# A change to a kernel

A Trainium2 kernel in raw Bass for eight cores. Each change is traced through the code before it is run; then its result is given, and at the end why.

## The inputs

From the reference program:

~~~python
D_MODEL = 1024
BATCH = 4
SEQ = 4096
DEPTH = 1
DEC_BATCH = 128
DEC_SEQ = 4
PAST_LEN = 16384
D_MIX = D_MODEL
D_ATTN = D_MIX // 2
D_GMLP = D_MIX - D_ATTN
HEAD_DIM = 64
N_HEADS = D_ATTN // HEAD_DIM
N_KV = 2
GQA = N_HEADS // N_KV
WINDOW = 128
ROPE_THETA = 10000.0
CHUNK = 128
G_DIM = 64
G_HEADS = D_GMLP // G_DIM
D_FF = 2816
EPS = 1e-6
Q_W = N_HEADS * HEAD_DIM
KV_W = N_KV * HEAD_DIM
D_IN = Q_W + 2 * KV_W + 2 * D_GMLP
def setup_inputs(seed: int = 0) -> dict:
    key = jax.random.key(seed)
    ks = jax.random.split(key, 24)
    f32 = jnp.float32
    w_buf = min(WINDOW, PAST_LEN)
    def nrm(k, shape, scale):
        return jax.random.normal(k, shape, f32) * scale
    def gain(k, shape):
        return 1.0 + 0.02 * jax.random.normal(k, shape, f32)
    return {
        "x_prompt": nrm(ks[0], (BATCH, SEQ, D_MODEL), 1.0),
        "x_sample": nrm(ks[1], (DEC_BATCH, DEC_SEQ, D_MODEL), 1.0),
        "cache_k_win": nrm(ks[2], (DEPTH, DEC_BATCH, w_buf, N_KV, HEAD_DIM), 1.0),
        "cache_v_win": nrm(ks[3], (DEPTH, DEC_BATCH, w_buf, N_KV, HEAD_DIM), 1.0),
        "norm_ffn1": gain(ks[4], (DEPTH, D_MODEL)),
        "ffn1_gate": nrm(ks[5], (DEPTH, D_MODEL, D_FF), D_MODEL ** -0.5),
        "ffn1_up": nrm(ks[6], (DEPTH, D_MODEL, D_FF), D_MODEL ** -0.5),
        "ffn1_down": nrm(ks[7], (DEPTH, D_FF, D_MODEL), D_FF ** -0.5),
        "norm_mix": gain(ks[8], (DEPTH, D_MODEL)),
        "w_in": nrm(ks[9], (DEPTH, D_MODEL, D_IN), D_MODEL ** -0.5),
        "attn_sinks": nrm(ks[10], (DEPTH, N_HEADS), 0.5),
        "gmlp_v_norm": gain(ks[11], (DEPTH, D_GMLP)),
        "gmlp_w_s": nrm(ks[12], (DEPTH, G_HEADS, CHUNK, CHUNK), CHUNK ** -0.5),
        "gmlp_b_s": gain(ks[13], (DEPTH, G_HEADS, CHUNK)),
        "norm_attn_out": gain(ks[14], (DEPTH, D_ATTN)),
        "norm_gmlp_out": gain(ks[15], (DEPTH, D_GMLP)),
        "w_out": nrm(ks[16], (DEPTH, D_MIX, D_MODEL), D_MIX ** -0.5),
        "norm_ffn2": gain(ks[17], (DEPTH, D_MODEL)),
        "ffn2_gate": nrm(ks[18], (DEPTH, D_MODEL, D_FF), D_MODEL ** -0.5),
        "ffn2_up": nrm(ks[19], (DEPTH, D_MODEL, D_FF), D_MODEL ** -0.5),
        "ffn2_down": nrm(ks[20], (DEPTH, D_FF, D_MODEL), D_FF ** -0.5),
        "norm_final": gain(ks[21], (D_MODEL,)),
    }
~~~

## The kernel

This version passes the check below. Parts that the changes do not touch are left out, as marked.

~~~python
# ... lines 1 to 4 stand in the diff
import concourse.mybir as mybir
from concourse.bass_utils import run_bass_kernel_spmd
F32 = mybir.dt.float32
BF16 = mybir.dt.bfloat16
AF = mybir.ActivationFunctionType
ALU = mybir.AluOpType
P = 128
NTILES = 18
LAST = NTILES - 1
GT = 6
TOK = GT * P
NX = 12
TS = 384
DM = 1024
# ... lines 19 to 24 left out
EPS = 1e-6
GELU_C0 = 0.7978845608028654
GELU_SQ = 0.044715 ** 0.5
Z_OFF = {"q": 0, "kv": 512, "u": 768, "gv": 1280}
# ... lines 29 to 38 left out
def slot_tiles(s):
    if s == 0:
        return list(range(2 * GT))
    return list(range(1, GT)) if SLOTS[s] == (1, 0) else list(range(GT))
# ... lines 43 to 49 left out
def tile_no(s, j):
    return GT * SLOTS[s][1] + j
def row_no(s, j):
    return GT + j if s == STAGED else tile_no(s, j) % NX
# ... lines 54 to 80 left out
def base(gt):
    return FIRST[MIX_SLOT[gt // GT]] + MIX_DELAY[gt // GT] + MIX_STEP * (gt % GT)
def stages(u):
    return [(gt, u - base(gt)) for gt in range(NTILES) if -2 <= u - base(gt) <= 20]
def make_preps():
    at, no = {}, {}
    for s in range(len(SLOTS)):
        tiles = slot_tiles(s)
        for i, j in enumerate(tiles):
            no[s, j] = len(no)
            if s == 0 and j >= GT:
# ... lines 92 to 100 left out
    return at, no
PREP_AT, PREP_NO = make_preps()
# ... lines 103 to 105 left out
FIN_AT = {}
for _u, _x in enumerate(UNITS):
    if _x[0] == "dn" and SLOTS[_x[1]][0] == 1 and _x[2] == 1 and _x[4] == 1:
        FIN_AT[_u] = (_x[1], _x[3])
FIN_NO = {k: i for i, k in enumerate(FIN_AT.values())}
# ... lines 111 to 121 left out
def preps(u):
    return PREPS_BY_UNIT.get(u, [])
def late(gt):
    return 3 if gt == LAST else 0
def make_ring():
    number, free = {}, []
    def take(kind, key, sem, count):
        number[kind, key] = len(free)
        free.append((sem, count))
    def take_prep(s, j):
        take("t", (s, j), "v_hT", PREP_NO[s, j] + 1)
    for j in range(3):
        take_prep(0, j)
    for u in range(NU):
        x = UNITS[u]
        if u == 1:
# ... lines 138 to 143 stand in the diff
            take("g", n, "v_gs", n + 1)
            take("u", n, "v_hid", n + 1)
        else:
            d = DN_NO[x[1:]]
            take("d", d, "v_dres", d + 1)
        for s, j in preps(u):
            take_prep(s, j)
    return number, free
RING_NO, RING_FREE = make_ring()
def make_squares():
    no = {}
    for j in range(GT):
        no["prep", 0, j] = len(no)
    for u in range(-1, NU + TAIL):
# ... lines 158 to 164 stand in the diff
            if st == 8 and gt > 0:
                no["gv", gt] = len(no)
            if st == 13 and gt > 0:
                no["yg", gt] = len(no)
            if st == 14 + late(gt) and gt > 0:
                no["ya", gt] = len(no)
    return no
SQ_NO = make_squares()
# ... lines 173 to 183 stand in the diff
    nc = bass.Bass("TRN2", target_bir_lowering=False)
    es = contextlib.ExitStack()
    def din(name, shape, dt=F32):
        return nc.dram_tensor(name, list(shape), dt, kind="ExternalInput").ap()
    def dout(name, shape, dt=F32):
        return nc.dram_tensor(name, list(shape), dt, kind="ExternalOutput").ap()
    def sb(name, shape, dt):
        return es.enter_context(nc.sbuf_tensor(name, list(shape), dt))
    xin = din("xin", [NTILES, P, DM])
# ... lines 193 to 201 left out
    wout_d = din("wout", [KC, P, DM])
    gfin_d = din("gfin", [P, DM])
# ... lines 204 to 214 left out
    aside_d = nc.dram_tensor("aside", [2 * GT, P, DM], F32, kind="Internal").ap()
    scr_d = nc.dram_tensor("scr", [P, 6176], BF16, kind="Internal").ap()
    yout = dout("yout", [NTILES - 1, P, DM])
# ... lines 218 to 223 left out
    xres = sb("xres", [P, NX, DM], F32)
# ... lines 225 to 230 left out
    xsp = [sb(f"xsp{i}", [P, DM], BF16) for i in range(2)]
    xsm = sb("xsm", [P, DM], BF16)
    hTm = sb("hTm", [P, KC, 128], BF16)
    junk = sb("junk", [P, DM], BF16)
    mhalf = sb("mhalf", [P, 1], F32)
    stat = sb("stat", [P, 32], F32)
    gfin = sb("gfins", [P, DM], F32)
# ... lines 238 to 259 left out
    ya = sb("ya", [P, 512], F32)
# ... lines 261 to 263 left out
    yg = sb("yg", [P, 512], F32)
# ... lines 265 to 267 left out
    S = {n: es.enter_context(nc.semaphore(n)) for n in SEM_NAMES}
    d_x = [es.enter_context(nc.semaphore(f"d_x{i}")) for i in range(NX)]
# ... lines 270 to 292 left out
    def w_out(kc, a, b):
        return wreg[:, 14336 + kc * DM + a: 14336 + kc * DM + b]
# ... lines 295 to 309 left out
    def pe_program(e):
        def ring_bank(kind, key):
            a = RING_NO[kind, key]
            if a >= 3:
                sem, count = RING_FREE[a - 3]
                e.wait_ge(S[sem], count)
            return a % 3
        def norm_transpose(s, j):
            n = PREP_NO[s, j]
            b = ring_bank("t", (s, j))
            e.wait_ge(S["v_xsp"], n + 1)
            for kc in range(KC):
                i = e.transpose(bank_bf(b)[:, kc * 128:(kc + 1) * 128], xsp[n % 2][:, kc * 128:(kc + 1) * 128], identb)
            i.then_inc(S["pe_nt"], 1)
        def gate_up(s, c, si):
# ... lines 325 to 328 left out
            if c == 0:
                e.wait_ge(S["v_hT"], PREP_NO[s, (st + w - 1) // P] + 1)
# ... lines 331 to 353 left out
        def mix_transpose(gt):
            e.wait_ge(S["a_xsm"], gt + 1)
            if gt == 0:
                e.wait_ge(S["a_ktc"], CACHE_PARTS)
            if gt >= 1:
                e.wait_ge(S["a_kT"], gt)
            if gt >= 2:
                e.wait_ge(S["a_qT"], gt - 1)
                if gt % GT == 0:
# ... lines 363 to 367 left out
            i.then_inc(S["pe_ntm"], 1)
# ... lines 369 to 373 left out
        def q_proj(gt):
            e.wait_ge(S["v_hTm"], gt + 1)
            e.wait_ge(S["d_win"], 128)
            if gt >= 2:
                e.wait_ge(S["v_u"], gt - 1)
            project(4, "q", 512, "pe_q")
        def kv_proj(gt):
            e.wait_ge(S["v_hTm"], gt + 1)
# ... lines 382 to 384 left out
            if gt == 1:
                e.wait_ge(S["v_ropeR"], 1)
            if gt >= 2:
                e.wait_ge(S["v_gv"], gt - 1)
            project(5, "kv", 256, "pe_kv")
        def u_proj(gt):
            e.wait_ge(S["v_ropeR"], gt + 1)
            project(4, "u", 512, "pe_uz")
        def gv_proj(gt):
            e.wait_ge(S["v_ropeR"], gt + 1)
            e.wait_ge(S["a_vaug"], gt + 1)
            project(5, "gv", 512, "pe_gv")
        def qk_transpose(gt):
            e.wait_ge(S["v_kdup"], gt + 1)
            e.wait_ge(S["v_hTm"], gt + 1)
            if gt >= 1:
                e.wait_ge(S["v_qkr"], gt)
            if gt >= 2:
                e.wait_ge(S["v_yg1"], gt - 1)
            for j in (range(4, 6) if gt == 0 else range(6)):
                i = e.transpose(bank_bf(3)[:, j * 128:(j + 1) * 128], qkr[:, j * 128:(j + 1) * 128], identb)
            i.then_inc(S["pe_qkT"], 1)
        def scores(gt, blk):
            ks = kT[(gt - 1 + blk) % 2]
            e.wait_ge(S["a_kT"], gt + 1)
            e.wait_ge(S["a_qT"], gt)
            for par in range(2):
                if blk == 0 and gt >= 2:
                    e.wait_ge(S["v_x2"], gt - 1)
                if blk == 1:
                    e.wait_ge(S["a_exp"], 4 * (gt - 1) + par + 1)
# ... lines 416 to 420 left out
                i.then_inc(S["pe_sc"], 1)
        def attend(gt):
            e.wait_ge(S["p_mask"], 4 * gt)
            e.wait_ge(S["a_vaug"], gt + 1)
            for g in range(2):
# ... lines 426 to 432 left out
                i.then_inc(S["pe_pv"], 1)
        def sample_scores(gt, part):
            if part == 0:
                e.wait_ge(S["a_kT"], gt + 1)
                e.wait_ge(S["a_qT"], gt)
# ... lines 438 to 452 left out
        def sample_attend(gt, part):
            if part == 0:
                e.wait_ge(S["v_smask"], 4)
                e.wait_ge(S["d_ldv"], 16)
                e.wait_ge(S["a_vaug"], gt + 1)
                e.wait_ge(S["v_u"], gt)
# ... lines 459 to 469 left out
        def sample_transpose(gt):
            e.wait_ge(S["a_soT"], 1)
            e.wait_ge(S["a_sexp"], 4)
            for g in range(2):
                for hh in range(4):
                    i = e.transpose(ps[0:64, 6 + g, hh * 65:(hh + 1) * 65],
                                    ya[0:65, (4 * g + hh) * 64:(4 * g + hh + 1) * 64], identf[0:65, 0:65])
                i.then_inc(S["pe_pv"], 1)
        def gmlp(gt):
            e.wait_ge(S["v_gvn"], gt)
            if gt % GT < GT - 1:
                e.wait_ge(S["v_hTm"], gt + 2)
# ... lines 482 to 491 left out
            i.then_inc(S["pe_gm"], 1)
        def c_transpose(gt):
            e.wait_ge(S["v_yan"], gt)
            e.wait_ge(S["a_ygn"], gt)
            if gt % GT < GT - 1:
                e.wait_ge(S["a_kT"], gt + 2)
                e.wait_ge(S["a_qT"], gt + 1)
# ... lines 499 to 502 left out
        def out_proj(gt):
            e.wait_ge(S["v_cT"], gt)
            e.wait_ge(S["d_wout"], 128)
            e.wait_ge(S["v_ya"], 2 * gt)
# ... lines 507 to 511 left out
        def keep_busy(n):
            for _ in range(n):
                e.matmul(bank(7), lhsT=identb, rhs=masks[:, 1:5, :], start=True, stop=True)
        def mix_step(gt, st):
# ... lines 516 to 529 left out
            elif st == 15 + late(gt):
                c_transpose(gt)
            elif st == 16 + late(gt):
# ... lines 533 to 552 left out
                i.then_inc(S["pe_bs"], 1)
            if u == SETUP_C + 3:
                e.wait_ge(S["a_bsamp"], 1)
                e.matmul(ps[0:64, 5, :], lhsT=rep[:, :], rhs=bsamp, start=True, stop=True).then_inc(S["pe_ws"], 1)
        def cache_transpose(k):
            e.wait_ge(S["v_ckb"], k + 1)
            if k >= 1:
                e.wait_ge(S["a_ktc"], k)
            for i in range(8):
# ... lines 562 to 576 stand in the diff
            else:
                down(*UNITS[u][1:])
            for gt, st in stages(u):
                mix_step(gt, st)
            for s, j in preps(u):
                norm_transpose(s, j)
            if u < FIRST[1]:
                setup(u)
            if u - 5 in CACHE_AT:
                cache_transpose(CACHE_AT.index(u - 5))
    def act_program(e):
        def square_sum(key, src, width, col):
# ... lines 589 to 595 stand in the diff
            f, g = SLOTS[s]
            if s == STAGED:
                e.wait_ge(S[f"d_st{j % 3}"], 16 * (j // 3 + 1))
            elif f == 0:
                e.wait_ge(d_x[tile_no(s, j) % NX], 16)
            else:
                e.wait_ge(S["v_x2"], tile_no(s, j))
            if n >= 8:
                e.wait_ge(S["v_xsp"], n - 7)
            square_sum(("prep", s, j), x_row(s, j), DM, 16 + n % 8)
        def prep_scale(s, j):
            n = PREP_NO[s, j]
            e.wait_ge(S["p_rp"], n + 1)
            e.wait_ge(S["pe_nt"], n - 1)
            e.activation(out=xsp[n % 2][:, :], in_=x_row(s, j), func=AF.Identity,
                         scale=stat[:, 16 + n % 8:17 + n % 8]).then_inc(S["v_xsp"], 1)
        def fin_sum(s, j):
            n = FIN_NO[s, j]
            e.wait_ge(S["v_dres"], DN_NO[s, 1, j, 1] + 1)
            if n >= 4:
                e.wait_ge(S["v_fin"], n - 3)
            square_sum(("fin", (s, j)), xres[:, row_no(s, j), :], DM, 24 + n % 4)
        def gate_tanh(s, c, si):
            w = slot_segs(s)[si][1]
            n = gu_no(s, c, si)
            e.wait_ge(S["pe_g"], n + 1)
            if n >= 2:
                e.wait_ge(S["v_hid"], n - 1)
            e.activation(out=th[n % 2][:, 0:w], in_=ps[:, RING_NO["g", n] % 3, 0:w], func=AF.Tanh,
                         scale=0.5).then_inc(S["a_th"], 1)
        def mix_sum(gt):
            if gt < GT:
                e.wait_ge(S["v_dres"], DN_NO[0, 1, gt, 1] + 1)
            else:
                e.wait_ge(d_x[gt % NX], 48 if gt < NX else 32)
            if gt >= 2:
                e.wait_ge(S["a_xsm"], gt - 1)
            square_sum(("mix", gt), xres[:, gt % NX, :], DM, gt % 2)
        def mix_scale(gt):
            e.wait_ge(S["p_rx"], gt + 1)
            if gt >= 1:
                e.wait_ge(S["pe_ntm"], gt)
            e.activation(out=xsm[:, :], in_=xres[:, gt % NX, :], func=AF.Identity,
                         scale=stat[:, gt % 2:gt % 2 + 1]).then_inc(S["a_xsm"], 1)
        def yg_scale(gt):
            if gt >= 2:
                e.wait_ge(S["pe_cT"], gt - 1)
            e.wait_ge(S["p_ryg"], gt)
            e.activation(out=ygn[:, :], in_=yg[:, :], func=AF.Identity, scale=stat[:, 4:5]).then_inc(S["a_ygn"], 1)
        def v_evac(gt):
            e.wait_ge(S["pe_kv"], gt + 1)
            if gt >= 3:
                e.wait_ge(S["pe_pv"], 2 * (gt - 2))
            if gt >= 16:
                if gt == LAST:
                    e.wait_ge(S["d_okv"], 32)
                e.activation(out=vro[:, :], in_=ps[:, 5, 128:256], func=AF.Copy).then_inc(S["a_vro"], 1)
            e.activation(out=vaug[gt % 3][:, :, 0:64], in_=ps[:, 5, 128:256].rearrange("p (g d) -> p g d", g=2),
                         func=AF.Copy).then_inc(S["a_vaug"], 1)
        def kq_evac(gt):
            e.wait_ge(S["pe_qkT"], gt + 1)
            if gt >= 2:
                e.wait_ge(S["pe_sc"], 4 * (gt - 1))
            e.activation(out=kT[gt % 2][:, :, :], in_=bank_bf(3)[:, 512:768].rearrange("p (g s) -> p g s", g=2),
                         func=AF.Copy).then_inc(S["a_kT"], 1)
            if gt > 0:
                e.activation(out=qT[:, :, :], in_=bank_bf(3)[:, 0:512].rearrange("p (j q) -> p j q", j=4),
                             func=AF.Copy).then_inc(S["a_qT"], 1)
        def u_square(gt):
            e.wait_ge(S["pe_uz"], gt)
            e.wait_ge(S["v_qkr"], gt)
            e.wait_ge(S["v_kdup"], gt + 1)
            if gt >= 16:
                e.wait_ge(S["v_kro"], gt - 15)
            e.activation(out=gl_u, in_=bank(4), func=AF.Square, scale=GELU_SQ).then_inc(S["a_squ"], 1)
        def gv_square(gt):
            e.wait_ge(S["pe_gv"], gt)
            e.activation(out=gl_gv, in_=bank(5), func=AF.Square, scale=GELU_SQ).then_inc(S["a_sqgv"], 1)
        def u_tanh(gt):
            e.wait_ge(S["v_inu"], gt)
            e.activation(out=gl_u, in_=gl_u, func=AF.Tanh, scale=GELU_C0).then_inc(S["a_thu"], 1)
        def gv_tanh(gt):
            e.wait_ge(S["v_ingv"], gt)
            e.activation(out=gl_gv, in_=gl_gv, func=AF.Tanh, scale=GELU_C0).then_inc(S["a_thgv"], 1)
        def gv_sum(gt):
            e.wait_ge(S["v_gv"], gt)
            if gt >= 2:
                e.wait_ge(S["v_gvn"], gt - 1)
            if gt == LAST:
                e.wait_ge(S["v_gvo"], 1)
            square_sum(("gv", gt), gv_s, 512, 2)
        def ya_sum(gt):
            e.wait_ge(S["v_ya"], 2 * gt)
            if gt >= 2:
                e.wait_ge(S["v_yan"], gt - 1)
            square_sum(("ya", gt), ya[:, :], 512, 3)
        def yg_sum(gt):
            e.wait_ge(S["v_yg2"], gt)
            if gt >= 2:
                e.wait_ge(S["a_ygn"], gt - 1)
            square_sum(("yg", gt), yg[:, :], 512, 4)
        def exps(gt, blk):
            if gt == 1:
                e.wait_ge(S["d_scr"], 32 * CACHE_PARTS)
            for par in range(2):
                pi = 2 * blk + par
                e.wait_ge(S["pe_sc"], 4 * (gt - 1) + pi + 1)
                if gt >= 2:
                    e.wait_ge(S["pe_pv"], 2 * (gt - 1))
                e.activation(out=PT[:, pi, :], in_=bank(6 + par), func=AF.Exp, scale=0.125).then_inc(S["a_exp"], 1)
        def sample_exps(gt):
            e.wait_ge(S["pe_pv"], 2 * (gt - 1))
            e.wait_ge(S["pe_ssc"], 1)
            for par in range(2):
                e.activation(out=PT[:, par, 0:256], in_=ps[:, 6 + par, 0:256], func=AF.Exp,
                             scale=0.125).then_inc(S["a_sexp"], 1)
                e.activation(out=PT[0:64, 2 + par, 0:256], in_=ps[0:64, 6 + par, 256:512], func=AF.Exp,
                             scale=0.125).then_inc(S["a_sexp"], 1)
        def sample_evac(gt):
            e.wait_ge(S["pe_spv"], 1)
            e.wait_ge(S["v_yan"], gt - 1)
            e.activation(out=ya[0:65, :], in_=ps[0:65, 4, :], func=AF.Copy).then_inc(S["a_soT"], 1)
        def mix_early(gt, st):
            if st == 13 and gt > 0:
                yg_sum(gt)
            if st == -2:
                if gt >= 2:
                    e.wait_ge(S["v_ropeR"], gt - 1)
# ... lines 724 to 735 left out
            elif st == 14 + late(gt):
# ... lines 737 to 769 left out
            e.activation(out=vaugc_s.rearrange("p (b g d) -> p b g d", b=4, g=2)[:, :, :, 0:64],
                         in_=cvst.rearrange("p (b g d) -> p b g d", b=4, g=2), func=AF.Copy).then_inc(S["a_vaugc"], 1)
        def cache_keys(k):
            e.wait_ge(S["pe_ktc"], k + 1)
            if k >= 1:
                e.wait_ge(S["d_scr"], 32 * k)
            e.activation(out=kTc_s, in_=bank_bf(3), func=AF.Copy).then_inc(S["a_ktc"], 1)
        e.dma_start(out=masks[:, :, :], in_=masks_d.rearrange("p (m q) -> p m q", m=5)).then_inc(S["d_c0"], 16)
# ... lines 778 to 797 stand in the diff
                mix_after(gt, st)
            if u < FIRST[1]:
                setup(u)
            if u - 4 in CACHE_AT:
                cache_values(CACHE_AT.index(u - 4))
# ... lines 803 to 815 stand in the diff
            if n >= 2:
                e.wait_ge(S["pe_nt"], n - 1)
            e.tensor_scalar(out=xsp[n % 2][:, :], in0=x_row(s, j), scalar1=stat[:, 16 + n % 8:17 + n % 8], scalar2=None,
                            op0=ALU.mult).then_inc(S["v_xsp"], 1)
        def prep_gain(s, j):
            n = PREP_NO[s, j]
            e.wait_ge(S["pe_nt"], n + 1)
            if s > 0 and j == slot_tiles(s)[0]:
                e.wait_ge(S["pe_u"], UNIT_GU[FIRST[s]])
            e.tensor_tensor(out=hT_cols(j * P, (j + 1) * P),
# ... lines 826 to 834 stand in the diff
            if n == 0:
                e.wait_ge(S["d_gfin"], 16)
            e.wait_ge(S["p_rf"], n + 1)
            e.scalar_tensor_tensor(out=row, in0=row, scalar=stat[:, 24 + n % 4:25 + n % 4], in1=gfin[:, :],
                                   op0=ALU.mult, op1=ALU.mult).then_inc(S["v_fin"], 1)
        def gate_prod(s, c, si):
            st, w = slot_segs(s)[si]
            n = gu_no(s, c, si)
            t = th[n % 2][:, 0:w]
            e.wait_ge(S["a_th"], n + 1)
            e.scalar_tensor_tensor(out=t, in0=t, scalar=1.0, in1=ps[:, RING_NO["g", n] % 3, 0:w], op0=ALU.add,
                                   op1=ALU.mult).then_inc(S["v_gs"], 1)
        def up_prod(s, c, si):
# ... lines 848 to 852 left out
            e.tensor_tensor(out=hid_cols(c % HC, st, st + w), in0=ps[:, RING_NO["u", n] % 3, 0:w], in1=t,
                            op=ALU.mult).then_inc(S["v_hid"], 1)
        def residual(s, h, j, m):
            d, gt = DN_NO[s, h, j, m], tile_no(s, j)
            rows = 64 if gt == LAST else P
            xr = xres[0:rows, row_no(s, j), m * 512:(m + 1) * 512]
            if h == 1:
                e.wait_ge(S["v_dres"], DN_NO[s, 0, j, m] + 1)
            elif SLOTS[s][0] == 0:
                e.wait_ge(d_x[row_no(s, j)], 32 if s == STAGED else 16)
            else:
                e.wait_ge(S["v_x2"], gt)
# ... lines 865 to 873 stand in the diff
                e.wait_ge(S["pe_kv"], gt)
            if gt >= 2:
                e.wait_ge(S["pe_gv"], gt - 1)
            e.tensor_tensor(out=hTm[:, :, :], in0=bank_bf(3).rearrange("p (k q) -> p k q", k=KC),
                            in1=gfm[:, 1, :].unsqueeze(2).broadcast_to([P, KC, 128]), op=ALU.mult).then_inc(S["v_hTm"], 1)
        def rotary(gt):
            h0 = 8 if gt == 0 else 0
            tab = ropet[gt % 2]
# ... lines 882 to 885 left out
            if gt > 0:
                e.wait_ge(S["pe_q"], gt)
            if gt == 0:
                e.wait_ge(S["a_vaugc"], CACHE_PARTS)
            e.wait_ge(S["pe_kv"], gt + 1)
            e.wait_ge(S["a_vaug"], gt + 1)
            e.wait_ge(S[f"d_rope{gt % 2}"], 16 * (gt // 2 + 1))
            e.tensor_tensor(out=ropeA[:, 64 * h0:640].rearrange("p (h d) -> p h d", d=64),
                            in0=z.rearrange("p (h d) -> p h d", d=64),
                            in1=tab[:, 0:64].unsqueeze(1).broadcast_to([P, nh, 64]),
                            op=ALU.mult).then_inc(S["v_ropeA"], 1)
            e.tensor_tensor(out=r4[:, :, 0, :], in0=z4[:, :, 1, :],
                            in1=tab[:, 64:96].unsqueeze(1).broadcast_to([P, nh, 32]), op=ALU.mult)
            e.tensor_tensor(out=r4[:, :, 1, :], in0=z4[:, :, 0, :],
                            in1=tab[:, 96:128].unsqueeze(1).broadcast_to([P, nh, 32]),
                            op=ALU.mult).then_inc(S["v_ropeR"], 1)
            e.wait_ge(S["v_ropeA"], gt + 1)
            e.wait_ge(S["v_ropeR"], gt + 1)
            if gt >= 1:
                e.wait_ge(S["pe_qkT"], gt)
            e.tensor_tensor(out=qkr[:, 512:768].rearrange("p (g u d) -> p g u d", g=2, u=2),
                            in0=ropeA[:, 512:640].rearrange("p (g d) -> p g d", g=2).unsqueeze(2).broadcast_to([P, 2, 2, 64]),
                            in1=ropeR[:, 512:640].rearrange("p (g d) -> p g d", g=2).unsqueeze(2).broadcast_to([P, 2, 2, 64]),
                            op=ALU.add).then_inc(S["v_kdup"], 1)
            if gt >= 16:
                if gt == LAST:
                    e.wait_ge(S["d_okv"], 32)
                e.tensor_tensor(out=kro[:, :], in0=ropeA[:, 512:640], in1=ropeR[:, 512:640],
                                op=ALU.add).then_inc(S["v_kro"], 1)
            if gt > 0:
                e.tensor_tensor(out=qkr[:, 0:512], in0=ropeA[:, 0:512], in1=ropeR[:, 0:512],
                                op=ALU.add).then_inc(S["v_qkr"], 1)
        def u_inner(gt):
            e.wait_ge(S["a_squ"], gt)
            e.scalar_tensor_tensor(out=gl_u, in0=gl_u, scalar=1.0, in1=bank(4), op0=ALU.add,
                                   op1=ALU.mult).then_inc(S["v_inu"], 1)
        def u_out(gt):
            e.wait_ge(S["a_thu"], gt)
            if gt == 1:
                e.wait_ge(S["d_scr"], 32 * CACHE_PARTS)
            e.scalar_tensor_tensor(out=u_s, in0=gl_u, scalar=1.0, in1=bank(4), op0=ALU.add,
                                   op1=ALU.mult).then_inc(S["v_u"], 1)
        def gv_inner(gt):
            e.wait_ge(S["a_sqgv"], gt)
            e.scalar_tensor_tensor(out=gl_gv, in0=gl_gv, scalar=1.0, in1=bank(5), op0=ALU.add,
                                   op1=ALU.mult).then_inc(S["v_ingv"], 1)
        def gv_out(gt):
            e.wait_ge(S["a_thgv"], gt)
            if gt == LAST:
# ... lines 935 to 943 stand in the diff
                e.wait_ge(S["pe_gm"], gt - 1)
            e.scalar_tensor_tensor(out=gvnb[:, :], in0=gv_s, scalar=stat[:, 2:3], in1=gvg[:, :],
                                   op0=ALU.mult, op1=ALU.mult).then_inc(S["v_gvn"], 1)
            if gt >= 16:
                e.scalar_tensor_tensor(out=gv_s, in0=gv_s, scalar=stat[:, 2:3], in1=gvg[:, :],
                                       op0=ALU.mult, op1=ALU.mult).then_inc(S["v_gvo"], 1)
        def attn_out(gt, g):
            if gt == 1 and g == 0:
# ... lines 952 to 954 left out
            den = stat[:, 8 + 4 * g:12 + 4 * g]
            e.wait_ge(S["pe_pv"], n)
            e.tensor_tensor(out=den.unsqueeze(2), in0=pv[:, :, 64:65], in1=esink[:, 4 * g:4 * g + 4].unsqueeze(2),
                            op=ALU.add).then_inc(S["v_den"], 1)
            e.wait_ge(S["v_den"], n)
            e.reciprocal(out=den, in_=den).then_inc(S["v_rec"], 1)
            e.wait_ge(S["v_rec"], n)
            if gt == LAST:
                e.wait_ge(S["pe_pv"], n - g + 1)
            e.tensor_tensor(out=ya[:, g * 256:(g + 1) * 256].rearrange("p (h d) -> p h d", d=64), in0=pv[:, :, 0:64],
                            in1=den.unsqueeze(2).broadcast_to([P, 4, 64]), op=ALU.mult).then_inc(S["v_ya"], 1)
        def sample_masks(gt):
            for par in range(2):
                for part in range(2):
# ... lines 969 to 971 left out
                    e.tensor_tensor(out=prob, in0=prob,
                                    in1=masks[0:rows, 3, mcol:mcol + 64].unsqueeze(1).broadcast_to([rows, 4, 64]),
                                    op=ALU.mult).then_inc(S["v_smask"], 1)
        def yg_make(gt):
            bcol = 8 if gt == LAST else 0
            e.wait_ge(S["pe_gm"], gt)
            e.tensor_tensor(out=yg[:, :].rearrange("p (h d) -> p h d", d=64),
                            in0=bank(3).rearrange("p (h d) -> p h d", d=64),
                            in1=bsT[:, bcol:bcol + 8].unsqueeze(2).broadcast_to([P, 8, 64]),
                            op=ALU.add).then_inc(S["v_yg1"], 1)
# ... lines 982 to 999 stand in the diff
                e.wait_ge(S["pe_op"], gt - 1)
            e.tensor_tensor(out=cT[:, :, :], in0=bank_bf(3).rearrange("p (k q) -> p k q", k=KC),
                            in1=gfm[:, 3, :].unsqueeze(2).broadcast_to([P, KC, 128]), op=ALU.mult).then_inc(S["v_cT"], 1)
        def mix_residual(gt):
            e.wait_ge(S["pe_op"], gt)
            for a in range(2):
                xr = xres[:, gt % NX, a * 512:(a + 1) * 512]
# ... lines 1007 to 1025 stand in the diff
                sample_masks(gt)
            elif st == 15 + late(gt):
                ya_scale(gt)
# ... lines 1029 to 1038 stand in the diff
            if st == 1:
                mix_gain(gt)
            elif st == 3:
                rotary(gt)
            elif gt == 0:
                return
            elif st == 12 + late(gt):
                attn_out(gt, 0)
            elif st == 15 + late(gt):
                c_gain(gt)
            elif st == 16 + late(gt):
                mix_residual(gt)
        def setup(u):
            if u == SETUP_C:
                e.wait_ge(S["d_c1"], 144)
                e.tensor_copy(out=identf[:, :], in_=identb)
                e.tensor_tensor(out=wsT[:, :, :], in0=wsraw.rearrange("p (h t) -> p h t", h=8),
                                in1=trilT.unsqueeze(1).broadcast_to([P, 8, 128]), op=ALU.mult)
                e.tensor_tensor(out=ws4b[:, :, :], in0=ws4r[:, :].rearrange("p (h s) -> p h s", h=8),
                                in1=tril4[:, :].rearrange("p (h s) -> p h s", h=8), op=ALU.mult)
# ... lines 1059 to 1061 left out
            if u == SETUP_C + 4:
                e.wait_ge(S["pe_ws"], 1)
                e.tensor_tensor(out=wsamp[:, :, :], in0=ps[0:64, 5, :].rearrange("p (h t) -> p h t", h=8),
                                in1=dmask[:, :].unsqueeze(1).broadcast_to([64, 8, 64]), op=ALU.mult).then_inc(S["v_wsamp"], 1)
        def cache_copy(k):
            if k == 0:
                e.memset(vaugc_s.rearrange("p (b g d) -> p b g d", b=4, g=2)[:, :, :, 64:65], 1.0).then_inc(S["v_ones"], 1)
            else:
                e.wait_ge(S["pe_ktc"], k)
            e.wait_ge(S["d_ck"], 16 * (k + 1))
            e.tensor_copy(out=ckb.rearrange("p (bg u d) -> p bg u d", u=2, d=64),
# ... lines 1073 to 1102 stand in the diff
                mix_early(gt, st)
            if u < NU and UNITS[u][0] == "gu":
                gate_prod(*UNITS[u][1:])
            for gt, st in stages(u):
                mix_middle(gt, st)
            if u < NU:
                if UNITS[u][0] == "gu":
                    up_prod(*UNITS[u][1:])
                else:
# ... lines 1112 to 1114 left out
            for s, j in preps(u):
# ... lines 1116 to 1120 left out
    def pool_program(e):
# ... lines 1122 to 1130 left out
            if s > KEEP_FROM[k] and c in KEPT[k]:
                qk = (NFC * KEEP_FROM[k] + c) % 3
                e.wait_ge(S[f"d_keep{qk}"], 16 * kept_count(KEEP_FROM[k], c))
                e.dma_start(out=gus[q % 3][:, :], in_=keep_d[k, c, :, :]).then_inc(S[f"d_gu{q % 3}"], 16)
            else:
                e.dma_start(out=gus[q % 3][:, :], in_=wgu_d[SLOTS[s][0]][c, :, :]).then_inc(S[f"d_gu{q % 3}"], 16)
        def load_wd(s, h, m, part):
            a, b = WD_PART[part]
            if part == 0 and (s, h) != (0, 0):
# ... lines 1140 to 1154 stand in the diff
            for par in range(2):
                pi = 2 * blk + par
                prob = PT[:, pi, :].rearrange("p (h q) -> p h q", h=4)
                e.wait_ge(S["a_exp"], 4 * (gt - 1) + pi + 1)
                e.tensor_tensor(out=prob, in0=prob, in1=masks[:, mi, :].unsqueeze(1).broadcast_to([P, 4, 128]),
# ... lines 1160 to 1177 stand in the diff
                e.wait_ge(S["pe_u"], UNIT_GU[FIRST[1]])
                e.wait_ge(S["v_setup"], 1)
            if k == KC - 1:
                e.wait_ge(S["pe_dn"], DN_NO[0, 1, 2 * GT - 1, 1] + 1)
# ... lines 1182 to 1187 stand in the diff
        prep_rsqrt(0, 1)
        prep_rsqrt(0, 2)
        load_gu(2)
        prep_rsqrt(0, 3)
        prep_rsqrt(0, 4)
        prep_rsqrt(0, 5)
        for u in range(NU + TAIL):
            if u - 2 in FIN_AT:
                fin_rsqrt(*FIN_AT[u - 2])
            for s, j in preps(u + 2):
# ... lines 1198 to 1215 left out
    def sp_program(e):
        def load_x(gt):
            i = GT + gt - NX if gt >= NX else gt
            if gt >= NX:
                e.wait_ge(S[f"d_aside{i - GT}"], 16)
            e.dma_start(out=xres[:, i, :], in_=xin[gt, :, :]).then_inc(d_x[i], 16)
        def put_aside(s, j):
            gt, i = (j, j) if s == 0 else (tile_no(s, j), GT + j)
            e.wait_ge(S["v_dres"], DN_NO[s, 1, j, 1] + 1)
            e.dma_start(out=aside_d[gt - GT, :, :], in_=xres[:, i, :]).then_inc(S[f"d_aside{i - GT}"], 16)
        def take_back(gt):
            i = gt % NX
            if gt < NX:
                e.wait_ge(S[f"d_aside{gt - GT}"], 32)
            elif i > 0:
                e.wait_ge(d_y[i], 16)
            else:
                e.wait_ge(S["a_xsm"], 1)
            e.dma_start(out=xres[:, i, :], in_=aside_d[gt - GT, :, :]).then_inc(d_x[i], 16)
        def load_staged(j):
# ... lines 1236 to 1239 left out
            if j >= 3:
                e.wait_ge(S["v_xsp"], PREP_NO[STAGED, j - 3] + 1)
            else:
                e.wait_ge(S["pe_dn"], 2 * 2 * GT)
# ... lines 1244 to 1261 left out
        def store_y(s, j):
            gt = tile_no(s, j)
            e.wait_ge(S["v_fin"], FIN_NO[s, j] + 1)
            e.dma_start(out=yout[gt - 1, :, :], in_=xres[:, row_no(s, j), :]).then_inc(d_y[row_no(s, j)], 16)
        def mix_step(gt, st):
            if gt < 16:
                return
            if st == 4:
                e.wait_ge(S["v_kro"], gt - 15)
                e.wait_ge(S["a_vro"], gt - 15)
# ... lines 1272 to 1277 left out
                        e.dma_start(out=vws_o[:, 124 + t, :], in_=vro[t * 16:(t + 1) * 16, :]).then_inc(S["d_okv2"], 16)
            if st == 7 and gt == LAST:
                e.wait_ge(S["pe_gv"], LAST)
                e.wait_ge(S["d_scr"], 32 * CACHE_PARTS)
                e.dma_start(out=wreg[:, 0:4096], in_=scr_d[:, 0:4096]).then_inc(S["d_ldk"], 16)
                e.dma_start(out=wreg[:, 4096:6176], in_=scr_d[:, 4096:6176]).then_inc(S["d_ldv"], 16)
            if st == 11:
                e.wait_ge(S["v_gvo"], gt - 15)
                if gt < LAST:
# ... lines 1287 to 1293 stand in the diff
                         (rep[:, :], rep_d[:, :]), (dmask[:, :], dmask_d[:, :])):
            e.dma_start(out=dst, in_=src).then_inc(S["d_c1"], 16)
        for u in range(NU + TAIL):
            if u < NU and UNITS[u][0] == "gu" and UNITS[u][1] in KEEP_FROM and UNITS[u][2] in KEPT[KEEP_FROM.index(UNITS[u][1])] and UNITS[u][3] == 0:
                keep_gu(UNITS[u][1], UNITS[u][2])
            if u - 1 in CACHE_AT:
                load_cache(CACHE_AT.index(u - 1))
            if u - 8 in CACHE_AT:
# ... lines 1302 to 1304 left out
            for j in range(GT):
                if u == PREP_AT[STAGED, j] - 5:
                    load_staged(j)
            if u - 3 in FIN_AT and FIN_AT[u - 3][0] != 3:
                store_y(*FIN_AT[u - 3])
# ... lines 1310 to 1312 left out
            if u < NU and UNITS[u][0] == "dn" and UNITS[u][1] in (0, 1) and UNITS[u][2] == 1 and UNITS[u][4] == 1:
                if UNITS[u][1] == 1 or UNITS[u][3] >= GT:
                    put_aside(UNITS[u][1], UNITS[u][3])
                if UNITS[u][1] == 1 and UNITS[u][3] == 1:
                    take_back(GT)
            if u == FIRST[2]:
                take_back(GT + 1)
            if u in (FIRST[2] + 5, FIRST[2] + 10, FIRST[2] + 15, FIRST[2] + 20):
                e.wait_ge(S["pe_u"], UNIT_GU[u])
                take_back(GT + 1 + (u - FIRST[2]) // 5)
            if FIRST[1] + 4 <= u < FIRST[1] + 22 and (u - FIRST[1] - 4) % 3 == 0:
                e.wait_ge(S["pe_u"], UNIT_GU[u])
                load_x(NX + (u - FIRST[1] - 4) // 3)
# ... lines 1326 to 1341 left out
        for i in range(NX):
            e.wait_ge(d_y[i], 32 if 1 <= i < GT else 16)
# ... lines 1344 to 1476 left out
~~~

## The check

Each version is built for the chip and then run in the instruction-level simulator with its race detector on. The run must end, and the outputs must be finite and agree with the reference within bounds. A version can fail by a data race, a semaphore race, a deadlock, NaN or inf, wrong values, a read of memory that it has not written, or a refusal by the build. The simulator fills memory that was never written with NaN and refuses most reads of bytes that still belong to an earlier tile.

## Change 1, to the kernel above

~~~diff
--- before.py
+++ after.py
@@ -1,4 +1,5 @@
 import contextlib
+import itertools
 import numpy as np
 import ml_dtypes
 import concourse.bass as bass
@@ -138,6 +139,7 @@
             take_prep(0, 3)
         if u == 2:
             take_prep(0, 4)
+        if u == 3:
             take_prep(0, 5)
         if x[0] == "gu":
             n = gu_no(*x[1:])
@@ -158,7 +160,11 @@
         if u - 1 in FIN_AT:
             no["fin", FIN_AT[u - 1]] = len(no)
         for s, j in preps(u + 3):
-            no["prep", s, j] = len(no)
+            if s > 0:
+                no["prep", s, j] = len(no)
+        for s, j in preps(u + 2):
+            if s == 0:
+                no["prep", s, j] = len(no)
         for gt, st in stages(u):
             if st == -2:
                 no["mix", gt] = len(no)
@@ -173,11 +179,11 @@
 SEM_NAMES = (
     "d_c0 d_c1 d_gfin d_ck d_cv d_scr d_ldk d_ldv d_gu0 d_gu1 d_gu2 d_wd0 d_wd1 d_win d_wout d_aside0 d_aside1 d_aside2 d_aside3 d_aside4 d_aside5 d_rope0 d_rope1 d_st0 d_st1 d_st2 "
     "d_keep0 d_keep1 d_keep2 d_okv d_okv2 d_og d_oc v_half v_setup a_esink pe_bs a_bsamp pe_ws v_wsamp v_ones v_ckb a_vaugc pe_ktc a_ktc "
-    "a_sq v_msp p_rp v_xsp pe_nt v_hT v_msf p_rf v_fin "
+    "a_sq p_eps p_rp v_xsp pe_nt v_hT p_rf v_fin "
     "pe_g pe_u a_th v_gs v_hid pe_dn v_dres "
-    "v_msx p_rx a_xsm pe_ntm v_hTm pe_q pe_kv pe_uz pe_gv a_vaug a_vro v_ropeA v_ropeR v_qkr v_kdup v_kro "
-    "pe_qkT a_kT a_qT a_squ v_inu a_thu v_u a_sqgv v_ingv a_thgv v_gv v_msgv p_rgv v_gvn v_gvo "
-    "pe_sc a_exp p_mask pe_pv v_den v_rec v_ya pe_gm v_yg1 v_yg2 v_msya p_rya v_msyg p_ryg v_yan a_ygn "
+    "p_rx a_xsm pe_ntm v_hTm pe_q pe_kv pe_uz pe_gv a_vaug a_vro v_ropeA v_ropeR v_qkr v_kdup v_kro "
+    "pe_qkT a_kT a_qT a_squ v_inu a_thu v_u a_sqgv v_ingv a_thgv v_gv p_rgv v_gvn v_gvo "
+    "pe_sc a_exp p_mask pe_pv v_den v_rec v_ya pe_gm v_yg1 v_yg2 p_rya p_ryg v_yan a_ygn "
     "pe_cT v_cT pe_op v_x2 pe_ssc a_sexp v_smask pe_spv a_soT"
 ).split()
 def build_program():
@@ -562,15 +568,16 @@
                 t = e.transpose(bank_bf(3)[:, i * 128:(i + 1) * 128], ckb[:, i * 128:(i + 1) * 128], identb)
             t.then_inc(S["pe_ktc"], 1)
         e.wait_ge(S["d_c0"], 32)
-        keep_busy(20)
+        keep_busy(12)
         for j in range(3):
             norm_transpose(0, j)
-            keep_busy((18, 3, 6)[j])
+            keep_busy((8, 8, 6)[j])
         for u in range(NU):
             if u == 1:
                 norm_transpose(0, 3)
             if u == 2:
                 norm_transpose(0, 4)
+            if u == 3:
                 norm_transpose(0, 5)
             if UNITS[u][0] == "gu":
                 gate_up(*UNITS[u][1:])
@@ -589,7 +596,7 @@
             n = SQ_NO[key]
             if n >= 1:
                 e.wait_ge(S["a_sq"], n)
-            e.activation(out=junk[:, 0:width], in_=src, func=AF.Square,
+            e.activation(out=junk[:, 0:width], in_=src, func=AF.Square, scale=width ** -0.5,
                          accum_out=stat[:, col:col + 1]).then_inc(S["a_sq"], 1)
         def prep_sum(s, j):
             n = PREP_NO[s, j]
@@ -778,20 +785,23 @@
         e.dma_start(out=gfm[:, :, :], in_=gfm_d.rearrange("p (g k) -> p g k", g=4)).then_inc(S["d_c0"], 16)
         e.wait_ge(S["v_half"], 1)
         e.activation(out=stat[:, 31:32], in_=mhalf[:, :], func=AF.Square)
-        for j in range(GT):
+        for j in range(4):
             prep_sum(0, j)
-            if j == 4:
-                prep_scale(0, 3)
-        prep_scale(0, 4)
+        prep_scale(0, 3)
         for u in range(NU + TAIL):
-            if u == 1:
-                prep_scale(0, 5)
             if u < NU and UNITS[u][0] == "gu":
                 gate_tanh(*UNITS[u][1:])
             if u - 1 in FIN_AT:
                 fin_sum(*FIN_AT[u - 1])
+            if u in (0, 1):
+                prep_sum(0, 4 + u)
+                prep_scale(0, 4 + u)
             for s, j in preps(u + 3):
-                prep_sum(s, j)
+                if s > 0:
+                    prep_sum(s, j)
+            for s, j in preps(u + 2):
+                if s == 0:
+                    prep_sum(s, j)
             for gt, st in stages(u):
                 mix_early(gt, st)
             for gt, st in stages(u):
@@ -803,13 +813,6 @@
             if u - 6 in CACHE_AT:
                 cache_keys(CACHE_AT.index(u - 6))
     def dve_program(e):
-        def mean_of(col, width, eps):
-            return e.tensor_scalar(out=stat[:, col:col + 1], in0=stat[:, col:col + 1], scalar1=1.0 / width,
-                                   scalar2=eps, op0=ALU.mult, op1=ALU.add)
-        def prep_mean(s, j):
-            n = PREP_NO[s, j]
-            e.wait_ge(S["a_sq"], SQ_NO["prep", s, j] + 1)
-            mean_of(16 + n % 8, DM, EPS).then_inc(S["v_msp"], 1)
         def prep_scale(s, j):
             n = PREP_NO[s, j]
             e.wait_ge(S["p_rp"], n + 1)
@@ -826,9 +829,6 @@
                             in0=bank_bf(RING_NO["t", (s, j)] % 3).rearrange("p (k q) -> p k q", k=KC),
                             in1=gfm[:, 2 * SLOTS[s][0], :].unsqueeze(2).broadcast_to([P, KC, 128]),
                             op=ALU.mult).then_inc(S["v_hT"], 1)
-        def fin_mean(s, j):
-            e.wait_ge(S["a_sq"], SQ_NO["fin", (s, j)] + 1)
-            mean_of(24 + FIN_NO[s, j] % 4, DM, EPS).then_inc(S["v_msf"], 1)
         def fin_scale(s, j):
             n = FIN_NO[s, j]
             row = xres[:, row_no(s, j), :]
@@ -865,9 +865,6 @@
             e.wait_ge(S["pe_dn"], d + 1)
             e.scalar_tensor_tensor(out=xr, in0=ps[0:rows, RING_NO["d", d] % 3, :], scalar=0.25, in1=xr, op0=ALU.mult,
                                    op1=ALU.add).then_inc(S["v_dres"], 1)
-        def mix_mean(gt):
-            e.wait_ge(S["a_sq"], SQ_NO["mix", gt] + 1)
-            mean_of(gt % 2, DM, EPS).then_inc(S["v_msx"], 1)
         def mix_gain(gt):
             e.wait_ge(S["pe_ntm"], gt + 1)
             if gt >= 1:
@@ -935,9 +932,6 @@
                 e.wait_ge(S["d_og"], 16)
             e.scalar_tensor_tensor(out=gv_s, in0=gl_gv, scalar=1.0, in1=bank(5), op0=ALU.add,
                                    op1=ALU.mult).then_inc(S["v_gv"], 1)
-        def gv_mean(gt):
-            e.wait_ge(S["a_sq"], SQ_NO["gv", gt] + 1)
-            mean_of(2, 512, 4 * EPS).then_inc(S["v_msgv"], 1)
         def gv_norm(gt):
             e.wait_ge(S["p_rgv"], gt)
             if gt >= 2:
@@ -982,18 +976,12 @@
             e.wait_ge(S["v_yg1"], gt)
             e.scalar_tensor_tensor(out=yg[:, :], in0=yg[:, :], scalar=0.5, in1=u_s, op0=ALU.mult,
                                    op1=ALU.mult).then_inc(S["v_yg2"], 1)
-        def ya_mean(gt):
-            e.wait_ge(S["a_sq"], SQ_NO["ya", gt] + 1)
-            mean_of(3, 512, EPS).then_inc(S["v_msya"], 1)
         def ya_scale(gt):
             if gt >= 2:
                 e.wait_ge(S["pe_cT"], gt - 1)
             e.wait_ge(S["p_rya"], gt)
             e.tensor_scalar(out=yan[:, :], in0=ya[:, :], scalar1=stat[:, 3:4], scalar2=None,
                             op0=ALU.mult).then_inc(S["v_yan"], 1)
-        def yg_mean(gt):
-            e.wait_ge(S["a_sq"], SQ_NO["yg", gt] + 1)
-            mean_of(4, 512, EPS).then_inc(S["v_msyg"], 1)
         def c_gain(gt):
             e.wait_ge(S["pe_cT"], gt)
             if gt >= 2:
@@ -1007,19 +995,15 @@
                 i = e.tensor_tensor(out=xr, in0=bank(6 + a), in1=xr, op=ALU.add)
             i.then_inc(S["v_x2"], 1)
         def mix_early(gt, st):
-            if st == -1:
-                mix_mean(gt)
-            elif gt == 0:
+            if gt == 0:
                 return
-            elif st == 6:
+            if st == 6:
                 u_inner(gt)
             elif st == 7:
                 gv_inner(gt)
                 u_out(gt)
             elif st == 8:
                 gv_out(gt)
-            elif st == 9:
-                gv_mean(gt)
             elif st == 10:
                 gv_norm(gt)
             elif st == 12 and gt == LAST:
@@ -1029,10 +1013,6 @@
         def mix_middle(gt, st):
             if st == 13 + late(gt) and gt > 0:
                 attn_out(gt, 1)
-            if st == 13 and gt > 0:
-                yg_mean(gt)
-            if st == 14 + late(gt) and gt > 0:
-                ya_mean(gt)
         def mix_after(gt, st):
             if st == 12 and gt > 0:
                 yg_make(gt)
@@ -1073,30 +1053,22 @@
                           in_=ckst.rearrange("p (bg d) -> p bg d", d=64).unsqueeze(2).broadcast_to([P, 8, 2, 64])
                           ).then_inc(S["v_ckb"], 1)
         e.memset(mhalf[:, :], -0.5).then_inc(S["v_half"], 1)
-        prep_mean(0, 0)
         prep_scale(0, 0)
         e.wait_ge(S["d_c0"], 32)
         prep_gain(0, 0)
-        prep_mean(0, 1)
         prep_scale(0, 1)
         prep_gain(0, 1)
-        prep_mean(0, 2)
         prep_scale(0, 2)
         prep_gain(0, 2)
-        for j in range(3, GT):
-            prep_mean(0, j)
         for u in range(NU + TAIL):
             if u == 1:
                 prep_gain(0, 3)
             if u == 2:
                 prep_gain(0, 4)
+            if u == 3:
                 prep_gain(0, 5)
-            if u - 2 in FIN_AT:
-                fin_mean(*FIN_AT[u - 2])
             if u - 3 in FIN_AT:
                 fin_scale(*FIN_AT[u - 3])
-            for s, j in preps(u + 2):
-                prep_mean(s, j)
             for s, j in preps(u + 1):
                 prep_scale(s, j)
             for gt, st in stages(u):
@@ -1140,15 +1112,19 @@
                 e.wait_ge(S["pe_dn"], DN_NO[(s, 0, slot_tiles(s)[-1], m) if h == 1 else (s - 1, 1, slot_tiles(s - 1)[-1], m)] + 1)
             e.dma_start(out=wds[m][:, a:b, :].rearrange("p c d -> p (c d)"),
                         in_=wd_d[SLOTS[s][0]][2 * h + m, :, a * 512:b * 512]).then_inc(S[f"d_wd{m}"], 16)
-        def power(col):
+        powers = itertools.count(1)
+        def power(col, eps=EPS):
+            e.tensor_scalar(out=stat[:, col:col + 1], in0=stat[:, col:col + 1], scalar1=eps, scalar2=None,
+                            op0=ALU.add).then_inc(S["p_eps"], 1)
+            e.wait_ge(S["p_eps"], next(powers))
             return e.tensor_tensor(out=stat[:, col:col + 1], in0=stat[:, col:col + 1], in1=mhalf[:, 0:1], op=ALU.pow)
         def prep_rsqrt(s, j):
             n = PREP_NO[s, j]
-            e.wait_ge(S["v_msp"], n + 1)
+            e.wait_ge(S["a_sq"], SQ_NO["prep", s, j] + 1)
             power(16 + n % 8).then_inc(S["p_rp"], 1)
         def fin_rsqrt(s, j):
             n = FIN_NO[s, j]
-            e.wait_ge(S["v_msf"], n + 1)
+            e.wait_ge(S["a_sq"], SQ_NO["fin", (s, j)] + 1)
             power(24 + n % 4).then_inc(S["p_rf"], 1)
         def mask(gt, blk):
             mi = 1 if blk else (2 if gt == 1 else 0)
@@ -1160,18 +1136,18 @@
                                 op=ALU.mult).then_inc(S["p_mask"], 1)
         def mix_step(gt, st):
             if st == -1:
-                e.wait_ge(S["v_msx"], gt + 1)
+                e.wait_ge(S["a_sq"], SQ_NO["mix", gt] + 1)
                 power(gt % 2).then_inc(S["p_rx"], 1)
             elif gt == 0:
                 return
             elif st == 9:
-                e.wait_ge(S["v_msgv"], gt)
-                power(2).then_inc(S["p_rgv"], 1)
+                e.wait_ge(S["a_sq"], SQ_NO["gv", gt] + 1)
+                power(2, 4 * EPS).then_inc(S["p_rgv"], 1)
             elif st == 14 + late(gt):
-                e.wait_ge(S["v_msya"], gt)
+                e.wait_ge(S["a_sq"], SQ_NO["ya", gt] + 1)
                 power(3).then_inc(S["p_rya"], 1)
             if st == 13:
-                e.wait_ge(S["v_msyg"], gt)
+                e.wait_ge(S["a_sq"], SQ_NO["yg", gt] + 1)
                 power(4).then_inc(S["p_ryg"], 1)
         def load_w_in(k):
             if k == 0:
@@ -1182,6 +1158,7 @@
             e.dma_start(out=w_in(k, 0, DIN), in_=win_d[k, :, :]).then_inc(S["d_win"], 16)
         def load_w_out(k):
             e.dma_start(out=w_out(k, 0, DM), in_=wout_d[k, :, :]).then_inc(S["d_wout"], 16)
+        e.wait_ge(d_x[0], 16)
         load_gu(0)
         prep_rsqrt(0, 0)
         load_gu(1)
@@ -1287,7 +1264,10 @@
                     e.dma_start(out=gvp_o[:, :], in_=gv_s).then_inc(S["d_og"], 16)
                 else:
                     e.dma_start(out=gvs_o[:, :], in_=gv_s[0:64, :]).then_inc(S["d_og"], 16)
-        for gt in range(2 * GT):
+        for gt in range(3):
+            load_x(gt)
+        e.wait_ge(d_x[1], 16)
+        for gt in range(3, 2 * GT):
             load_x(gt)
         for dst, src in ((gvg[:, :], gvg_d[:, :]), (esink[:, :], sinks_d[:, :]), (wsraw, wsT_d[:, :]), (trilT, trilT_d[:, :]),
                          (bsT[:, :], bsT_d[:, :]), (ws4r[:, :], ws4_d[:, :]), (tril4[:, :], tril4_d[:, :]),
~~~

### Trace

1. The diff, hunk by hunk.
- `import itertools`: a new name, used later by `powers`.
- `make_ring`, `pe_program` and `dve_program` move tile (0,5) from u == 2 to u == 3. This touches the ring banks, `pe_nt` and `v_hT`.
- `make_squares` numbers `s == 0` preps from `preps(u + 2)`; others stay at `preps(u + 3)`.
- `SEM_NAMES` drops six `v_ms*` names and adds `p_eps`.
- `keep_busy` counts change on PE (bank 7).
- `square_sum` gains `scale=width ** -0.5`.
- ACT now sums tiles 0 to 3, scales tile 3, then does sum and scale of tiles 4 and 5 at u = 0 and 1.
- DVE loses all the `*_mean` functions and calls, which touched `stat` columns.
- Pool's `power` adds eps, waits on `p_eps`, then takes the power. Its callers wait on `a_sq`.
- Pool waits on `d_x[0]`; SP waits on `d_x[1]` after three loads.

2. Arithmetic. Before, the sum of x² was multiplied by 1/width with eps added. Now (x·width^-0.5)² sums to the mean, and Pool adds eps. For "gv" the width is 512 and eps is `4 * EPS`, as in the removed `mean_of(2, 512, 4 * EPS)`. The values agree.

3. `power`'s order on Pool. `tensor_scalar` increments `p_eps`, `e.wait_ge(S["p_eps"], next(powers))` follows, and then the pow reads the same column. The counter starts at 1 and advances once per call, in trace order. Only Pool increments it. The operands `stat` and `mhalf` are in SBUF, so the rule that GpSimd cannot reach PSUM is met. `mhalf` is written by DVE with `v_half`; ACT waits on `v_half` before its first sum, and Pool waits on `a_sq`, so the read of `mhalf` stays ordered.

4. Square numbers. (0,0) to (0,5) take 0 to 5. ACT issues 0 to 3, then 4 at u = 0 and 5 at u = 1. Could another square come between 4 and 5? The earlier ACT loop began with `preps(3)` at u = 0, while the old numbering visited `preps(2)` at u = -1. A nonempty `preps(2)` would have taken a number that no ACT sum met. The passing program therefore implies that it is empty. Then at u = 0 nothing comes from the new `preps(u + 2)`, and at u = 1 `preps(3)` follows tile 5. The `s > 0` preps and the stages begin later in the slots, though UNITS is left out. Later trips have the same order in both places: fin, s > 0, s == 0, stages.

5. Column reuse. `stat[:, 16 + n % 8]` for n = 8 waits for `v_xsp` >= 1, so tile 0's scale is done. Mix columns wait on `a_xsm`, fin columns on `v_fin`, gv on `v_gvn`, ya on `v_yan` and yg on `a_ygn`. Those consumers follow Pool's pow, so the in-place eps add and pow both precede the next sum.

6. The waits that left with the removed DVE blocks. Before, Pool's `prep_rsqrt(0, 3)` waited for `v_msp` >= 4. That increment stood in DVE's `for j in range(3, GT): prep_mean(0, j)`, behind `prep_scale(0, 2)` and `prep_gain(0, 2)`. `prep_gain(0, 2)` waits for `pe_nt` >= 3, and the third transpose waits for `v_xsp` >= 3. So p_rp >= 4 used to imply that tile 2 had been scaled and transposed. Now `prep_rsqrt(0, 3)` waits for `a_sq` >= 4, which comes from ACT alone. What still orders ACT's scale of tile 3 after DVE's scale of tile 2?

7. Two engines increment `v_xsp`. DVE scales n = 0, 1, 2; ACT scales n = 3, 4, 5. With n = 3, ACT's code has:
`e.wait_ge(S["p_rp"], n + 1)`, which is p_rp >= 4;
`e.wait_ge(S["pe_nt"], n - 1)`, which is pe_nt >= 2;
then a write of `xsp[1]` and `.then_inc(S["v_xsp"], 1)`.
pe_nt >= 2 means tiles 0 and 1 were transposed, so `v_xsp` had reached 2. It says nothing of tile 2. p_rp >= 4 means that Pool finished tiles 0 to 3; Pool's part needs `a_sq` and the `load_gu` issues, none of which waits on DVE's tile 2 in the printed lines.

8. DVE for tile 2, in queue order: `prep_gain(0, 1)` waits for pe_nt >= 2 and runs over 1024 columns; then `prep_scale(0, 2)` waits for p_rp >= 3 and pe_nt >= 1, writes `xsp[0]` and increments `v_xsp`. So at pe_nt = 2 both ACT's tile 3 and DVE's gain followed by tile 2 become free to go. DVE has a full instruction ahead of its scale and ACT has none, provided that p_rp is already 4.

9. PE's `norm_transpose(0, 2)` does `e.wait_ge(S["v_xsp"], n + 1)`, which is v_xsp >= 3. With `v_xsp` at 2, either DVE's increment (tile 2) or ACT's increment (tile 3) meets it. In the second case PE reads `xsp[0]` while DVE has not written tile 2 there. `ring_bank` for allocation 2 adds no wait, since a = 2 is below 3. PE's `keep_busy(8)` runs before this wait and delays it, but is not an ordering. Nothing else in PE's path waits for DVE's tile 2. One wait can thus be met by different, unordered increments.

10. Does the new load order close it? SP sends tiles 0 to 2, waits for `d_x[1]`, and sends the rest, so tile 3 arrives later. Tile 3's arrival is not tied to DVE or to `v_xsp`; it only makes the bad order less or more probable in time. The race stands as an absence of ordering.

11. Tiles 4 and 5. ACT's n = 4 waits for pe_nt >= 3, which implies that the count had reached 3; with n = 3 on ACT ahead of it, that order is sound apart from the above. DVE's (0,6) needs p_rp >= 7, hence the sum of (0,6), which ACT issues after `prep_scale(0, 5)`; the Trainium skill's ScalarE queue is strict FIFO, so that handover looks sound if `a_sq` order carries completion.

12. Tile 5 at u = 3. Ring, PE and DVE agree on the order (0,3), (0,4), (0,5). If the second segment's c == 0 unit were u = 2, PE would wait for v_hT >= 6 before the transpose of (0,5), a hang. UNITS is left out, so this is not decided. It would come after tile 2 anyway.

13. Pool now meets s == 0 sums made in the same ACT unit, after `gate_tanh`. Lines 1198 to 1215 are left out, so the loads around them cannot be placed; no fault is claimed. The `d_x[0]` and `d_x[1]` waits at 16 are met only by the first load of each row, whose SP issue needs nothing of Pool. These close.

14. Weighing. The numbering, eps and column reuse hold. The removal of `prep_mean(0, 3)` on DVE also removed the only order between two incrementers of `v_xsp`. PE's wait for 3 is the first place where it shows, at the start of the run. The same gap allows a data race on `xsp[0]`, but the semaphore's ambiguous wait is its cause and exists on every schedule. The forecast is a semaphore race on `v_xsp`, with the data race as the second possibility.

Verdict before the run: it fails with a semaphore race (chance of passing: 8 in 100).

### Result

The version failed with a semaphore race.

~~~text
SemaphoreRace: PE (I-93) waits for semaphore $148 v_xsp >= 3, which can be met by Activation (I-9857) (incremented it to 3) and also by DVE (I-11785) (incremented it to 4): on hardware the wait may pass after either.
~~~

## Trying a fix

Steps 6 to 9 found it: PE (I-93) is the `v_xsp` >= 3 wait for tile 2. Activation (I-9857), counting 3, is tile 3's scale; DVE (I-11785), counting 4, is tile 2's. ACT's scale must follow DVE's third increment; waiting in ACT's `prep_scale` leaves Pool alone.

~~~diff
--- before.py
+++ after.py
@@ -615,4 +615,5 @@
             e.wait_ge(S["p_rp"], n + 1)
             e.wait_ge(S["pe_nt"], n - 1)
+            e.wait_ge(S["v_xsp"], n)
             e.activation(out=xsp[n % 2][:, :], in_=x_row(s, j), func=AF.Identity,
                          scale=stat[:, 16 + n % 8:17 + n % 8]).then_inc(S["v_xsp"], 1)
~~~

For tile 3 the new wait asks for `v_xsp` >= 3, which only DVE's three scales can supply, so ACT's increment becomes the fourth. Tiles 4 and 5 wait for counts that ACT itself has completed. DVE's tile 2 needs only the first three sums, Pool's powers and two transposes, so no cycle appears. The remaining risk is the move of tile (0,5) to u == 3, whose first reader depends on the left-out UNITS, or another order lost with the DVE means. Chance of passing: 85 in 100.

The patched version passed the check.

The pass confirms that the added wait cures the race on a simulated run, not run on a chip. Tile 3's scale can no longer overlap DVE's tile 2; for tiles 4 and 5 the wait asks for counts that ACT's own scales supply. The forecast's "needs only the first three sums, Pool's powers and two transposes" is false: DVE also passes `e.wait_ge(S["d_c0"], 32)` first. That wait closes no cycle, since ACT issues the DMAs that raise `d_c0` before its sums. Making Pool's `prep_rsqrt(0, 3)` wait for the same count is another place (not run).

## Why change 1 failed

The rule behind the message: an increment that a `>=` wait does not count, but which can also meet it in place of a counted one, must be ordered after the wait, or after the increments that the wait counts. ACT's increment for tile 3 was ordered after neither. `v_xsp` is shared by DVE for n = 0, 1, 2 and ACT for n = 3, 4, 5, so the handover needs its own order. Before the change `v_msp` >= 4 gave it, since DVE's `prep_mean(0, 3)` stood behind `prep_gain(0, 2)`.

A chip could be harmed (not run): the Trainium skill's architecture page says that engines run in parallel and synchronize only through semaphores, so PE could transpose tile 0's old contents of `xsp[0]`.

The trace in hindsight. Steps 6 to 9 decided it, and they hold.

Step 14's second possibility, the data race on `xsp[0]`, has the same cause and is closed in the patched version, since there PE's count of 3 implies tile 2. Step 12's doubt about a hang at u == 3 rested on left-out UNITS; the patched version keeps that schedule and ends, which settles it for the simulator. Step 11 held the n = 6 handover sound under a condition; the patched version adds no wait there and passes. Step 13 rested on left-out Pool lines, and step 4 inferred from the earlier pass that `preps(2)` is empty.

To carry over. When a change moves work off an engine and drops its semaphore, check every counter incremented by two engines: the dropped increment may have been the only thing ordering one engine's increments after the other's.
